# A change to a kernel

A Trainium2 kernel in raw Bass. Each change is traced through the code before it is run; then its result is given, and at the end why.

## The inputs

From the reference program:

~~~python
D_MODEL = 1024
BATCH = 1
SEQ = 256
DEPTH = 2
N_A_LAYERS = DEPTH // 2
N_B_LAYERS = DEPTH - N_A_LAYERS
N_DENSE = (DEPTH + 1) // 2
N_MOE = DEPTH // 2
RMS_EPS = 1e-6
A_HEADS = 4
A_INNER = D_MODEL
A_HEAD_DIM = A_INNER // A_HEADS
A_CONV = 4
A_CHUNK = 64
B_HEADS = 16
B_HEAD_DIM = D_MODEL // B_HEADS
B_KV_GROUPS = 4
B_REP = B_HEADS // B_KV_GROUPS
CMP_LEN = 32
CMP_STRIDE = 16
CMP_HIDDEN = 256
SEL_BLOCK = 64
SEL_TOPN = 16
WINDOW = 512
NSA_Q_BLOCK = 32
FORCED_SCORE = 1e4
FFN_DENSE = 2816
N_EXPERTS = 8
TOP_K = 2
FFN_EXPERT = 3584
FFN_TOKEN_BLOCK = 128
kernel_name = "yoco_mlstm_nsa_moe_block"
_drawn_inputs = setup_inputs
def setup_inputs(seed: int = 0) -> dict:
    key = jax.random.key(seed)
    ks = jax.random.split(key, 24)
    f32 = jnp.float32
    def nrm(k, shape, s):
        return jax.random.normal(k, shape, f32) * s
    D = D_MODEL
    HD = B_HEADS * B_HEAD_DIM
    GD = B_KV_GROUPS * B_HEAD_DIM
    i_bias = nrm(ks[4], (N_A_LAYERS, A_HEADS), 0.1)
    f_bias = jnp.linspace(3.0, 6.0, A_HEADS, dtype=f32)[None, :] + nrm(ks[5], (N_A_LAYERS, A_HEADS), 0.1)
    return {
        "x": nrm(ks[0], (BATCH, SEQ, D), 1.0),
        "norm_mix": 1.0 + nrm(ks[1], (DEPTH, D), 0.02),
        "norm_ffn": 1.0 + nrm(ks[2], (DEPTH, D), 0.02),
        "a_w_in": nrm(ks[3], (N_A_LAYERS, D, 4 * A_INNER + 2 * A_HEADS), D ** -0.5),
        "a_b_gate": jnp.concatenate([i_bias, f_bias], axis=-1),
        "a_conv": nrm(ks[6], (N_A_LAYERS, A_CONV, 2 * A_INNER), A_CONV ** -0.5),
        "a_norm_h": 1.0 + nrm(ks[7], (N_A_LAYERS, A_INNER), 0.02),
        "a_w_out": nrm(ks[8], (N_A_LAYERS, A_INNER, D), A_INNER ** -0.5),
        "norm_kv": 1.0 + nrm(ks[9], (D,), 0.02),
        "b_w_kv": nrm(ks[10], (D, 6 * GD), D ** -0.5),
        "b_cmp_pos": nrm(ks[11], (CMP_LEN, 2, B_HEAD_DIM), 0.02),
        "b_cmp_w1": nrm(ks[12], (2, CMP_LEN * B_HEAD_DIM, CMP_HIDDEN), (CMP_LEN * B_HEAD_DIM) ** -0.5),
        "b_cmp_w2": nrm(ks[13], (2, CMP_HIDDEN, B_HEAD_DIM), CMP_HIDDEN ** -0.5),
        "b_w_q": nrm(ks[14], (N_B_LAYERS, D, HD + 3 * B_HEADS), D ** -0.5),
        "b_b_gate": nrm(ks[15], (N_B_LAYERS, 3 * B_HEADS), 0.02),
        "b_w_out": nrm(ks[16], (N_B_LAYERS, HD, D), HD ** -0.5),
        "f_w_gu": nrm(ks[17], (N_DENSE, D, 2 * FFN_DENSE), D ** -0.5),
        "f_w_down": nrm(ks[18], (N_DENSE, FFN_DENSE, D), FFN_DENSE ** -0.5),
        "m_router": nrm(ks[19], (N_MOE, D, N_EXPERTS), D ** -0.5),
        "m_w_gu": nrm(ks[20], (N_MOE, N_EXPERTS, D, 2 * FFN_EXPERT), D ** -0.5),
        "m_w_down": nrm(ks[21], (N_MOE, N_EXPERTS, FFN_EXPERT, D), FFN_EXPERT ** -0.5),
        "norm_final": 1.0 + nrm(ks[22], (D,), 0.02),
    }
def setup_inputs(seed=0):
    import zlib
    import numpy as np
    out = dict(_drawn_inputs(seed))
    spreads = {}
    factors = {'norm_kv': 2.724, 'b_cmp_pos': 3.321, 'b_b_gate': 5.025, 'norm_final': 2.824}
    for name, (base, spread) in spreads.items():
        noise = np.random.default_rng([zlib.crc32(name.encode()), seed]).standard_normal(out[name].shape)
        drawn = base * np.exp(spread * noise) if base else spread * noise
        out[name] = __import__('jax').numpy.asarray(drawn.astype(out[name].dtype))
    for name, factor in factors.items():
        out[name] = (out[name] * factor).astype(out[name].dtype)
    return out
~~~

## The kernel

This version passes the check below. Parts that the changes do not touch are left out, as marked.

~~~python
import concourse.bass as bass
from concourse import mybir
from contextlib import ExitStack
P = 128
D, T = 1024, 256
NT, KD = T // P, D // P
HA, DA = 4, 256
HB, DB, G, R = 16, 64, 4, 4
NC_, CL, CS = 15, 32, 16
CH = 256
FD, NE, FE = 2816, 8, 3584
EPS = 1e-6
# ... lines 13 to 15 left out
SLOT = 2048
# ... lines 17 to 20 left out
CAP_B = 64
# ... lines 22 to 24 left out
AHEAD = 3
SC = 4
TURN = 4
C_GAIN = 0
C_CONV = C_GAIN + 56
# ... lines 30 to 35 left out
C_END = C_WS + KD * WS
def trunk(nc, x, packed, wts, moe, norm_ffn1, norm_final, out):
    F32, FR, I32 = mybir.dt.float32, mybir.dt.float32r, mybir.dt.int32
# ... lines 39 to 42 left out
    def sb(name, shape, dt=F32, at=None):
        size = 4
        for n in shape[1:]:
            size *= n
        if at is None:
            at = edge[0]
            edge[0] = (at + size + 31) // 32 * 32
        return nc.alloc_sbuf_tensor_at(name, list(shape), dt, offset=at), at
    raw, raw_at = sb("raw", [P, RAW, SLOT])
    w_hi, _ = sb("w_hi", [P, SPLIT, SLOT], FR)
    w_lo, _ = sb("w_lo", [P, RAW, SLOT], FR, raw_at)
    xs, _ = sb("xs", [P, NT, D])
    xn, xn_at = sb("xn", [P, NT, D])
    ht_hi, ht_at = sb("ht_hi", [P, KD, T], FR)
    ht_lo, _ = sb("ht_lo", [P, KD, T], FR)
    at_hi, a0 = sb("at_hi", [P, 22 * T], FR)
    at_lo, _ = sb("at_lo", [P, 22 * T], FR)
    arena_end = edge[0]
    sg, sg_at = sb("sg", [P, NT, 512])
    av, _ = sb("av", [P, NT, 512])
    pk, pk_at = sb("pk", [P, C_END])
    ws_hi, _ = sb("ws_hi", [P, KD, WS + NE], FR)
    ws_lo, _ = sb("ws_lo", [P, KD, WS], FR)
# ... lines 66 to 72 stand in the diff
    qk, _ = sb("qk", [P, 16, T], F32, o); o += 16 * T * 4
    va, _ = sb("va", [P, NT, HA, DA + 1], F32, o); o += NT * HA * (DA + 1) * 4
    og, _ = sb("og", [P, NT, D], F32, o); o += NT * D * 4
    wd, _ = sb("wd", [P, HA, 384], F32, o); o += HA * 384 * 4
    pd, _ = sb("pd", [P, 2, 384], F32, o); o += 2 * 384 * 4
# ... lines 78 to 86 stand in the diff
    xf, _ = sb("xf", [P, XW], F32, o); o += (XW * 4 + 31) // 32 * 32
    hidt, _ = sb("hidt", [P, 2, 2, G * NC_], F32, o); o += 4 * G * NC_ * 4
    vbd, _ = sb("vbd", [P, G, R * DB], F32, o); o += G * R * DB * 4
    dat, _ = sb("dat", [P, NT, T], F32, o); o += NT * T * 4
    att, _ = sb("att", [P, 2, 2, 32], F32, o); o += 128 * 4
    gat, _ = sb("gat", [P, NT, 48], F32, o); o += 96 * 4
    coef, _ = sb("coef", [P, 2, 32], F32, o); o += 64 * 4
    assert o <= arena_end, (o, arena_end)
    xc_hi, _ = sb("xc_hi", [P, XW], FR, ct_at)
# ... lines 96 to 102 stand in the diff
    junk, _ = sb("junk", [P, NT, D], F32, a0)
    pct, _ = sb("pct", [P, NT, 512], F32, xn_at)
    rows_g, _ = sb("rows_g", [P, D], F32, xn_at)
    y_hi, _ = sb("y_hi", [P, D], FR, xn_at)
    y_lo, _ = sb("y_lo", [P, D], FR, xn_at + D * 4)
    g1b, _ = sb("g1b", [P, D], F32, sg_at)
    gfb, _ = sb("gfb", [P, D], F32, ht_at)
    dcb, dcb_at = sb("dcb", [P, NT, HB, NC_])
    cval, _ = sb("cval", [P, NT, NC_])
    ones, _ = sb("ones", [P, P])
    tri1, _ = sb("tri1", [P, P])
    tri8, _ = sb("tri8", [P, NE, NE])
    at_b, hk_at = sb("at_b", [P, 28 * P], FR)
    selt, _ = sb("selt", [P, 2, 2 * P], FR)
    gcol, _ = sb("gcol", [P, 2])
# ... lines 118 to 123 stand in the diff
    gatej, _ = sb("gatej", [P, NT, COLS])
# ... lines 125 to 138 stand in the diff
        return ctx.enter_context(nc.semaphore(name))
    landed = [sem(f"landed{i}") for i in range(RAW)]
    s_hi, s_lo, s_used, s_hh = sem("hi_ready"), sem("lo_ready"), sem("slot_used"), sem("half_hi_ready")
# ... lines 142 to 160 left out
    s_g, s_silu, s_u, s_mul = sem("gate_half"), sem("silu_done"), sem("up_half"), sem("act_done")
    s_tp, s_tph, s_tpl = sem("act_transposed"), sem("at_hi_ready"), sem("at_lo_ready")
    s_kva, s_kvd = sem("kv_copied_act"), sem("kv_copied_dve")
# ... lines 164 to 170 stand in the diff
    s_as, s_ab, s_ae = sem("att_scores"), sem("att_biased"), sem("att_exp")
    s_cf, s_sca, s_scd = sem("coefficients_ready"), sem("att_scaled_act"), sem("att_scaled_dve")
    s_at, s_atc, s_av = sem("att_transposed"), sem("att_t_copied"), sem("att_out")
# ... lines 174 to 186 left out
    Q_SLOT = (57, 58, 63, 64)
# ... lines 188 to 190 left out
        ring = {id(raw): RAW, id(w_lo): RAW}.get(id(buf), SPLIT)
        return buf[:, n % ring, :].rearrange("p (a b) -> p a b", b=b)
# ... lines 193 to 198 stand in the diff
        return B[s % 3][:, b * 256:b * 256 + 256] if s else B[6 + b][:, 0:256]
    def num_banks(h):
# ... lines 201 to 208 left out
    def column(job):
        return slice(job, job + 1) if isinstance(job, int) else bass.ds(job, 1)
# ... lines 211 to 257 left out
    def _(pool):
        n = [0]
        g = nc.gpsimd
        def step(ins):
            n[0] += 1
            ins.then_inc(s_pc, 1)
            pool.wait_ge(s_pc, n[0])
        step(g.memset(ident[:], 0.0))
        step(g.affine_select(out=ident[:], in_=ident[:], compare_op=ALU.not_equal, fill=1.0, base=0,
                             pattern=[[-1, P]], channel_multiplier=1))
# ... lines 268 to 272 left out
        step(g.affine_select(out=nsel[:], in_=nsel[:], compare_op=ALU.not_equal, fill=-1.0, base=0,
                             pattern=[[-1, HA], [0, P]], channel_multiplier=1))
        step(g.memset(tri_mask[:], 0.0))
        step(g.affine_select(out=tri_mask[:, 0:P], in_=tri_mask[:, 0:P], compare_op=ALU.is_ge, fill=NEG,
                             base=0, pattern=[[1, P]], channel_multiplier=-1))
# ... lines 278 to 292 left out
        for t in range(NT):
# ... lines 294 to 300 left out
            step(g.affine_select(out=cval[:, t, :], in_=cval[:, t, :], compare_op=ALU.is_ge, fill=0.0,
                                 base=t * P - (CL - 1), pattern=[[-CS, NC_]], channel_multiplier=1))
        step(g.memset(tri1[:], 1.0))
        step(g.affine_select(out=tri1[:], in_=tri1[:], compare_op=ALU.is_gt, fill=0.0, base=0,
                             pattern=[[1, P]], channel_multiplier=-1))
        step(g.memset(tri8[:], 1.0))
        step(g.affine_select(out=tri8[:], in_=tri8[:], compare_op=ALU.is_gt, fill=0.0, base=0,
                             pattern=[[1, NE], [-1, NE]], channel_multiplier=0))
# ... lines 309 to 319 left out
        step(g.memset(fold[:], 0.0))
        for first in (0, CAP_B):
# ... lines 322 to 328 stand in the diff
        norm_tile(3, 0)
        pool.wait_ge(s_sq, NT * 3 + 2)
# ... lines 331 to 334 left out
        g.tensor_tensor(hg_lo[:, 0, :], xn[:, 0, :], hg_hi[:, 0, :].bitcast(F32), ALU.subtract).then_inc(s_hgl, 1)
        norm_rstd(4)
    @block.scalar
    def _(act):
        a = nc.scalar.activation
        done = [0]
        def split_to(m):
            while done[0] <= min(m, N0 - 1 + TURN):
                n = done[0]
                act.wait_ge(landed[n % RAW], 16 * (n // RAW + 1))
                if n >= SPLIT:
                    act.wait_ge(s_used, n - SPLIT + 1)
                a(w_hi[:, n % SPLIT, :], raw[:, n % RAW, :], ACT.Copy).then_inc(s_hi, 1)
                done[0] += 1
        def split_half(n, second):
# ... lines 350 to 353 left out
            a(w_hi[:, n % SPLIT, w], raw[:, n % RAW, w], ACT.Copy).then_inc(s_hi if second else s_hh, 1)
# ... lines 355 to 365 left out
        def tile_high(t, gain, base, banks, pairs=range(4)):
            for b in pairs:
                act.wait_ge(s_xt, base + 4 * t + b + 1)
                for k in (2 * b, 2 * b + 1):
                    ins = a(ht_hi[:, k, t * P:(t + 1) * P], B[banks[b]][:, (k % 2) * P:(k % 2 + 1) * P], ACT.Copy,
                            scale=pk[:, C_GAIN + 8 * gain + k:C_GAIN + 8 * gain + k + 1])
                ins.then_inc(s_hth, 1)
        def ht_high(p, gain, base, dst=ht_hi, banks=(0, 1, 2, 3)):
            for b in range(4):
# ... lines 375 to 377 left out
                for k in (2 * b, 2 * b + 1):
                    a(dst[:, k, :], B[banks[b]][:, (k % 2) * 256:(k % 2) * 256 + 256], ACT.Copy,
                      scale=pk[:, C_GAIN + 8 * gain + k:C_GAIN + 8 * gain + k + 1]).then_inc(s_hth, 1)
# ... lines 381 to 384 left out
        a(ws_hi[:, :, 0:WS], pk[:, C_WS:C_END].rearrange("p (k n) -> p k n", k=KD), ACT.Copy).then_inc(s_wshi, 1)
        def softplus():
            act.wait_ge(s_lnx, 1)
            a(rows[:, 2, :], rows[:, 2, :], ACT.Exp, scale=-1.0).then_inc(s_ac, 1)
            act.wait_ge(s_ac, 1)
            a(rows[:, 2, :], rows[:, 2, :], ACT.Ln, bias=consts[0:4, 1:2]).then_inc(s_lnd, 1)
        def em_rows():
            act.wait_ge(s_rows, 1)
            a(rows[:, 7, :], rows[:, 6, :], ACT.Exp, scale=-1.0).then_inc(s_rows, 1)
            act.wait_ge(s_cols, 1)
            a(small[:, 16:32], B[5][:, 0:16], ACT.Copy).then_inc(s_colc, 1)
        for s in range(8):
            split_to(s + AHEAD)
            act.wait_ge(s_used, QK0 + s + 1)
            for b in (0, 1):
                blk = 2 * s + b
                a(qk[:, blk, :], conv_bank(s, b)[:, 0:T], ACT.Copy,
                  scale=pk[:, C_CONV + 4 * blk + 3:C_CONV + 4 * blk + 4]).then_inc(s_qka, 1)
# ... lines 403 to 412 left out
        for c in range(2):
            split_to(V0 + 2 * c + 1 + AHEAD)
            for t in range(NT):
                tile_ready(act, s_v, c, t, V0 + 2 * c + 1)
                a(va[:, t, 2 * c:2 * c + 2, 0:DA], B[2 + t - 2 * c][:, :].rearrange("p (h d) -> p h d", h=2),
                  ACT.Copy).then_inc(s_vc, 1)
# ... lines 419 to 422 left out
        def head_out(h):
            act.wait_ge(s_den, h + 1)
            for t in range(NT):
                a(xn[:, t, h * DA:(h + 1) * DA], num_banks(h)[t][:, 0:DA], ACT.Copy,
                  scale=stats[:, 52 + t:53 + t]).then_inc(s_hs, 1)
# ... lines 428 to 452 left out
        def act_high(bank, dst, n):
            act.wait_ge(s_tp, n)
            a(dst, bank, ACT.Copy).then_inc(s_tph, 1)
# ... lines 456 to 458 left out
        for c in range(6):
# ... lines 460 to 462 left out
            for t in range(NT):
# ... lines 464 to 467 left out
                a(sg[:, t, 0:width], B[t][:, 0:width], ACT.Silu, scale=stats[:, 6 + t:7 + t]).then_inc(s_silu, 1)
            if c:
                dense_high(c - 1)
            split_to(n + (3 if c < 5 else 1) + AHEAD)
        dense_high(5)
        split_to(KV0 - 1 + AHEAD)
# ... lines 474 to 476 left out
        for i in range(4):
            split_to(KV0 + i + AHEAD)
            act.wait_ge(s_used, KV0 + i + 1)
            bank = B[4 + i % 2]
            lower = bank[0:64, :].rearrange("p (b t) -> p b t", b=2)
            if i < 2:
# ... lines 483 to 490 stand in the diff
                a(xc_hi[:], xf[:], ACT.Copy).then_inc(s_xch, 1)
# ... lines 492 to 499 stand in the diff
            split_to(W10 + 2 * c + 1 + AHEAD)
            act.wait_ge(s_used, W10 + 2 * c + 2)
            a(hid[:, c, :], B[6 + c][0:G * NC_, 0:CH], ACT.Silu).then_inc(s_hid, 1)
        act.wait_ge(s_sf, 1)
        a(sc[0:WS, 2, 0:T], B[2][0:WS, 0:T], ACT.Copy).then_inc(s_sfc, 1)
        q_copied(2)
        act.wait_ge(s_hidt, 1)
        a(hidt[:].rearrange("p c h n -> p (c h n)"), B[4][:, 0:4 * G * NC_], ACT.Copy).then_inc(s_hidc, 1)
        act.wait_ge(s_ngb, 2)
# ... lines 509 to 518 stand in the diff
        split_to(BO0 + 1)
        def v_copied(i):
            act.wait_ge(s_used, VV0 + i + 1)
            a(vv[:, :, i, :], B[4 + i][:, :].rearrange("p (t d) -> p t d", t=2), ACT.Copy).then_inc(s_kva, 2)
        def cmp_exp(t):
            act.wait_ge(s_cb, t + 1)
            a(pc[:, :, 0:NC_], pc[:, :, 0:NC_], ACT.Exp).then_inc(s_ce, 1)
        def cmp_t(t):
            act.wait_ge(s_ct, t + 1)
            a(pct[:, cmp_tile(t), :], B[7][:, :], ACT.Copy).then_inc(s_ctc, 1)
        def head_exp(n):
            lk = P * (head(n)[0] + 1)
            act.wait_ge(s_ab, n + 1)
            for b in range(2):
                v = sc[:, n % SC, b * lk:(b + 1) * lk]
                a(v, v, ACT.Exp, bias=att[:, 0, b, n:n + 1], accum_out=att[:, 1, b, n:n + 1]).then_inc(s_ae, 1)
        def head_t(n):
# ... lines 536 to 540 left out
            a(ptg[grp % 2][:, 0:blocks, n % R, :], B[(3, 6)[n % 2]][:, 0:blocks * P].rearrange("p (b q) -> p b q", b=blocks),
              ACT.Copy).then_inc(s_atc, 1)
        def group_high(grp):
            t, g = ORDER[grp]
            act.wait_ge(s_av, grp + 1)
            for odd in range(2):
                a(ht_hi[64 * odd:64 * odd + 64, 2 * g:2 * g + 2, t * P:(t + 1) * P],
                  B[4 + grp % 2][0:64, :].rearrange("p (k o q) -> p o k q", k=2, o=2)[:, odd, :, :],
                  ACT.Copy).then_inc(s_aoh, 1)
        head_exp(0)
        for n in range(2 * HB):
            first = sc[:, n % SC, 0:P * (head(n)[0] + 1)]
            act.wait_ge(s_cf, n + 1)
            a(first, first, ACT.Copy, scale=coef[:, 0, n:n + 1]).then_inc(s_sca, 1)
# ... lines 555 to 574 left out
        def gained_high(t):
            act.wait_ge(s_hgx, t + 1)
            a(hg_hi[:, t, :], xn[:, t, :], ACT.Copy).then_inc(s_hgh, 1)
# ... lines 578 to 590 left out
        def gathered_rows(h, bank, n):
            act.wait_ge(s_ga, n + h + 1)
            a(rows_g[:, h * 512:(h + 1) * 512], bank[:, :], ACT.Copy).then_inc(s_gr, 1)
        def gathered_high(h, bank, n, kind):
            first, width = (0, P) if kind == 0 else (4, CAP_B)
            act.wait_ge(s_gt, n + h + 1)
            a(ht_hi[:, first + 2 * h:first + 2 * h + 2, :].rearrange("p k (o t) -> p (k o) t", o=2)[:, :, 0:width],
              bank[:, :].rearrange("p (k t) -> p k t", k=4)[:, :, 0:width], ACT.Copy).then_inc(s_gah, 1)
        def places_copied(job, k):
            act.wait_ge(s_gs, job + 1)
            a(gcol[:, k:k + 1], B[6][:, 2 * P:2 * P + 1], ACT.Copy).then_inc(s_gc, 1)
            a(selt[:, k, :], B[6][:, 0:2 * P], ACT.Copy).then_inc(s_sgc, 1)
# ... lines 603 to 607 left out
        def phase(i, first, up, up_plus, down, gather, gather_job):
# ... lines 609 to 611 left out
            def split(m):
                while nxt[0] <= m and (up is not None or nxt[0] < length):
# ... lines 614 to 616 left out
                    a(w_hi[:, n % SPLIT, :], raw[:, n % RAW, :], ACT.Copy).then_inc(s_hi, 1)
                    nxt[0] += 1
            def used(m):
                act.wait_ge(s_used, i * (2 * JOB_SLOTS) + (first + m + 1))
            def high_a(c, plus):
                act.wait_ge(s_tp, (i + plus) * 7 + (11 + c + 1))
                a(at_hi[:, 4 * c * P:(4 * c + 4) * P], B[4 + c % 2][:, :], ACT.Copy).then_inc(s_tph, 1)
            def silu_b(c, plus):
                act.wait_ge(s_bt, (i + plus) * 7 + (c + 1))
                a(sgt[:, c % 2, :], B[4 + c % 2][:, 0:4 * CAP_B], ACT.Silu).then_inc(s_bsilu, 1)
            def high_b(c, plus):
                act.wait_ge(s_bact, (i + plus) * 7 + (c + 1))
                a(at_b[:, 4 * c * P:(4 * c + 4) * P].rearrange("p (k t) -> p k t", k=4)[:, :, 0:CAP_B],
                  avt[:, c % 2, :].rearrange("p (k t) -> p k t", k=4), ACT.Copy).then_inc(s_bhi, 1)
            for m in range(DOWN_SLOTS):
# ... lines 632 to 649 left out
                elif h == 0:
# ... lines 651 to 656 left out
                    a(sg[:, c % 2, :], B[0][:, :], ACT.Copy).then_inc(s_bg, 1)
# ... lines 658 to 661 left out
                else:
                    split(last + AHEAD)
                    used(last)
                    a(av[:, c % 2, :], B[1][:, :], ACT.Copy).then_inc(s_bu, 1)
# ... lines 666 to 678 left out
            if down is not None:
                act.wait_ge(s_gc, i * 2 + (down + 1))
                for h in range(2):
# ... lines 682 to 685 left out
                    a(y_hi[:, h * 512:(h + 1) * 512], B[2 + h][:, :], ACT.Copy, scale=gcol[:, down:down + 1]).then_inc(s_yh, 1)
# ... lines 687 to 703 left out
    def _(dve):
        v = nc.vector
        done, ch = [0], [0]
        def split_to(m):
            while done[0] <= min(m, N0 - 1 + TURN):
                n = done[0]
                dve.wait_ge(s_hi, n + 1)
                v.tensor_tensor(w_lo[:, n % RAW, :], raw[:, n % RAW, :], w_hi[:, n % SPLIT, :].bitcast(F32),
                                ALU.subtract).then_inc(s_lo, 1)
                done[0] += 1
# ... lines 714 to 720 left out
        def step(ins):
            ch[0] += 1
            ins.then_inc(s_dc, 1)
            dve.wait_ge(s_dc, ch[0])
        def normed_tile(i, t):
            dve.wait_ge(s_rstd, NT * i + t + 1)
            v.tensor_scalar(xn[:, t, :], xs[:, t, :], stats[:, 4 * i + 2 + t:4 * i + 3 + t], None,
                            ALU.mult).then_inc(s_xn, 1)
# ... lines 729 to 731 left out
        def tile_low(p, t, gain, banks, pairs=range(4)):
# ... lines 733 to 740 left out
        def ht_low(p, gain, hi=ht_hi, lo=ht_lo, banks=(0, 1, 2, 3), pairs=range(4)):
            for b in pairs:
                dve.wait_ge(s_hth, 8 * p + 2 * b + 2)
                for k in (2 * b, 2 * b + 1):
                    v.scalar_tensor_tensor(lo[:, k, :], B[banks[b]][:, (k % 2) * 256:(k % 2) * 256 + 256],
                                           pk[:, C_GAIN + 8 * gain + k:C_GAIN + 8 * gain + k + 1],
                                           hi[:, k, :].bitcast(F32), ALU.mult, ALU.subtract).then_inc(s_htl, 1)
# ... lines 748 to 759 left out
        first = slice(0, SLOT // 2), slice(SLOT // 2, SLOT)
        v.tensor_tensor(w_lo[:, 0, first[0]], raw[:, 0, first[0]], w_hi[:, 0, first[0]].bitcast(F32), ALU.subtract).then_inc(s_half0, 1)
        ht_low(0, 0, pairs=(0, 1))
        v.tensor_tensor(w_lo[:, 0, first[1]], raw[:, 0, first[1]], w_hi[:, 0, first[1]].bitcast(F32), ALU.subtract).then_inc(s_lo, 1)
        done[0] += 1
        ht_low(0, 0, pairs=(2, 3))
        dve.wait_ge(s_wshi, 1)
        small_weights = pk[:, C_WS:C_END].rearrange("p (k n) -> p k n", k=KD)
        v.tensor_tensor(ws_lo[:], small_weights, ws_hi[:, :, 0:WS].bitcast(F32), ALU.subtract).then_inc(s_wslo, 1)
        def gate_rows():
# ... lines 770 to 772 left out
            v.scalar_tensor_tensor(rows[:, 2, :], rows[:, 1, :], -1.0, rows[:, 1, :], ALU.mult, ALU.max).then_inc(s_lnx, 1)
            dve.wait_ge(s_lnx, 1)
            step(v.tensor_scalar(rows[:, 1, :], rows[:, 1, :], 0.0, None, ALU.min))
        def gate_scans():
# ... lines 777 to 782 left out
            v.tensor_tensor(rows[:, 6, :], rows[:, 3, :], rows[:, 5, :], ALU.add).then_inc(s_rows, 1)
# ... lines 784 to 802 left out
        v.tensor_tensor(ws_hi[:, :, WS:WS + NE], small_weights[:, :, 64:64 + NE], ws_hi[:, :, 64:64 + NE].bitcast(F32),
                        ALU.subtract).then_inc(s_wslo, 1)
# ... lines 805 to 811 left out
        def weighted(h):
# ... lines 813 to 816 left out
            v.scalar_tensor_tensor(pd[:, h % 2, :], B[4 + h % 2][:, 0:384], DA ** -0.5, wd[:, h, :],
                                   ALU.mult, ALU.mult).then_inc(s_p, 1)
# ... lines 819 to 860 left out
        def dense_low(c):
            for b in range(2 if c < 5 else 1):
                dve.wait_ge(s_tph, 2 * c + b + 1)
                dst = slice((4 * c + 2 * b) * T, (4 * c + 2 * b + 2) * T)
                v.tensor_tensor(at_lo[:, dst], B[4 + b][:, :], at_hi[:, dst].bitcast(F32), ALU.subtract).then_inc(s_tpl, 1)
        for c in range(6):
# ... lines 867 to 872 left out
            for t in range(NT):
# ... lines 874 to 877 left out
                v.scalar_tensor_tensor(av[:, t, 0:width], B[2 + t][:, 0:width], stats[:, 6 + t:7 + t], sg[:, t, 0:width],
                                       ALU.mult, ALU.mult).then_inc(s_mul, 1)
# ... lines 880 to 885 left out
        def token_blocks():
            for c in range(2):
                dve.wait_ge(s_kva, 2 * c + 2)
                dve.wait_ge(s_kvd, 2 * c + 2)
                dst = xf[:, 960 * c:960 * c + 960].rearrange("p (j n) -> p j n", j=16)
                for g in range(G):
                    src = ct[:, c, g, :]
                    blocks = bass.AP(src.tensor, src.offset, [list(src.ap[0]), [2, 16], [CS, NC_]])
                    pos = pk[:, C_POS + 16 * c:C_POS + 16 * c + 16].rearrange("p (j o) -> p j o", o=1).broadcast_to([P, 16, NC_])
                    ins = v.tensor_tensor(dst[:, :, g * NC_:(g + 1) * NC_], blocks, pos, ALU.add)
                    if g == G - 1:
# ... lines 897 to 901 left out
        for i in range(4):
            split_to(KV0 + i + AHEAD)
            dve.wait_ge(s_used, KV0 + i + 1)
            upper = B[4 + i % 2][64:128, :].rearrange("p (b t) -> p b t", b=2)
            if i < 2:
# ... lines 907 to 919 stand in the diff
                            B[2][:, T:T + 2 * WS].rearrange("p (t n) -> p t n", t=2)[:, :, col:col + 24],
                            pk[:, C_BG + 24 * n:C_BG + 24 * n + 24].rearrange("p (o n) -> p o n", o=1)
                            .broadcast_to([P, 2, 24]), ALU.add).then_inc(s_ngb, 1)
        dve.wait_ge(s_nge, 1)
# ... lines 924 to 929 stand in the diff
            if t:
                dve.wait_ge(s_ct, t)
            p = pc[:, :, 0:NC_]
            step(v.tensor_tensor(p, B[7][:, :].rearrange("p (h n) -> p h n", n=32)[:, :, 0:NC_], dcb[:, cmp_tile(t), :, :], ALU.add))
            step(v.tensor_reduce(cmx[:, 0, :], p, AX.X, ALU.max))
            v.tensor_tensor(p, p, cmx[:, 0, :].rearrange("p (h o) -> p h o", o=1).broadcast_to([P, HB, NC_]),
                            ALU.subtract).then_inc(s_cb, 1)
        def cmp_sums(t):
            dve.wait_ge(s_ce, t + 1)
            p = pc[:, :, 0:NC_]
            step(v.tensor_tensor(p, p, cval[:, cmp_tile(t), :].rearrange("p (o n) -> p o n", o=1).broadcast_to([P, HB, NC_]),
                                 ALU.mult))
            step(v.tensor_reduce(cmx[:, 1, :], p, AX.X, ALU.add))
        def cmp_probs(t):
            p = pc[:, :, 0:NC_]
            step(v.tensor_scalar(cmx[:, 1, :], cmx[:, 1, :], 1e-30, None, ALU.max))
            step(v.reciprocal(cmx[:, 1, :], cmx[:, 1, :]))
            gv = gat[:, cmp_tile(t), :].rearrange("p (h b) -> p h b", b=3)
            step(v.tensor_tensor(cmx[:, 1, :], cmx[:, 1, :], gv[:, :, 0], ALU.mult))
            v.tensor_tensor(p, p, cmx[:, 1, :].rearrange("p (h o) -> p h o", o=1).broadcast_to([P, HB, NC_]),
                            ALU.mult).then_inc(s_cp, 1)
        def head_bias(n):
            t, h = head(n)
            lk = P * (t + 1)
            dve.wait_ge(s_as, n + 1)
# ... lines 955 to 962 left out
        def head_scale(n):
            t, h = head(n)
            lk = P * (t + 1)
            dve.wait_ge(s_ae, 2 * n + 2)
            step(v.reciprocal(coef[:, :, n:n + 1], att[:, 1, :, n:n + 1]))
            v.tensor_tensor(coef[:, :, n:n + 1], coef[:, :, n:n + 1],
                            gat[:, t, 3 * h + 1:3 * h + 3].rearrange("p (b o) -> p b o", o=1), ALU.mult).then_inc(s_cf, 1)
            dve.wait_ge(s_cf, n + 1)
            last = sc[:, n % SC, lk:2 * lk]
            v.tensor_scalar(last, last, coef[:, 1, n:n + 1], None, ALU.mult).then_inc(s_scd, 1)
        def group_low(grp):
            t, g = ORDER[grp]
            dve.wait_ge(s_aoh, 2 * grp + 2)
            for odd in range(2):
                dst = (slice(64 * odd, 64 * odd + 64), slice(2 * g, 2 * g + 2), slice(t * P, (t + 1) * P))
                v.tensor_tensor(ht_lo[dst], B[4 + grp % 2][0:64, :].rearrange("p (k o q) -> p o k q", k=2, o=2)[:, odd, :, :],
                                ht_hi[dst].bitcast(F32), ALU.subtract).then_inc(s_aol, 1)
# ... lines 980 to 1000 left out
        def gained_low(t):
            dve.wait_ge(s_hgh, t + 1)
            v.tensor_tensor(hg_lo[:, t, :], xn[:, t, :], hg_hi[:, t, :].bitcast(F32), ALU.subtract).then_inc(s_hgl, 1)
        def gained(t):
            dve.wait_ge(s_rstd, NT * 3 + t + 1)
            dve.wait_ge(s_g1b, 16)
            v.scalar_tensor_tensor(xn[:, t, :], xs[:, t, :], stats[:, 14 + t:15 + t], g1b[:], ALU.mult, ALU.mult).then_inc(s_hgx, 1)
# ... lines 1008 to 1036 left out
        v.tensor_tensor(r[1], L, r[4][:, :, 0:1].broadcast_to([P, NT, NE]), ALU.subtract).then_inc(s_le, 1)
# ... lines 1038 to 1071 left out
        def job_tables(part):
# ... lines 1073 to 1089 left out
            elif part == 3:
                v.tensor_scalar(large, order, 4.5, None, ALU.is_gt).then_inc(s_dc, 1)
                v.tensor_scalar(number, order, 2.0, -1.0, ALU.mult, ALU.add).then_inc(s_dc, 1)
# ... lines 1093 to 1108 left out
            elif part == 7:
                row = rt[:, 14:16, :].rearrange("p a b -> p (a b)")
# ... lines 1111 to 1113 left out
                v.tensor_scalar(row[0:1, 0:1], rank[0:1, NE - 1:NE], float(PAIRS - 1), None, ALU.add).then_inc(s_dc, 1)
                v.tensor_reduce(row[0:1, 1:1 + NE], names[:, 0:NE, :], AX.X, ALU.add).then_inc(s_dc, 1)
                ch[0] += 2
                step(v.tensor_reduce(row[0:1, 1 + NE:1 + NE + 8:2], names[:, NE:12, :], AX.X, ALU.add))
                v.tensor_copy(tab[0:1, 0:32], row[0:1, 0:32]).then_inc(s_tab, 1)
# ... lines 1119 to 1131 left out
        def gathered_low(h, bank, n, kind):
            dve.wait_ge(s_gah, n + h + 1)
            if kind == 0:
                v.tensor_tensor(ht_lo[:, 2 * h:2 * h + 2, :].rearrange("p k t -> p (k t)"), bank[:, :],
                                ht_hi[:, 2 * h:2 * h + 2, :].rearrange("p k t -> p (k t)").bitcast(F32),
                                ALU.subtract).then_inc(s_gal, 1)
            else:
                both = ht_hi[:, 4 + 2 * h:6 + 2 * h, :].rearrange("p k (o t) -> p (k o) t", o=2)
                v.tensor_tensor(both[:, :, CAP_B:P], bank[:, :].rearrange("p (k t) -> p k t", k=4)[:, :, CAP_B:P],
                                both[:, :, 0:CAP_B].bitcast(F32), ALU.subtract).then_inc(s_gal, 1)
# ... lines 1142 to 1261 left out
    def _(pe):
        mm = nc.tensor.matmul
# ... lines 1264 to 1310 left out
        def wide(n, b, banks, kt0, nkt, first, last, sem_, hi=hth, lo=htl, fresh=None):
# ... lines 1312 to 1321 left out
        def down(n, banks, kt0, first, last, hi=hth, lo=htl, fresh=None):
# ... lines 1323 to 1334 left out
        def down_two(n, banks, kt0, first, last, turns, fresh=None):
            for t in range(NT):
                for half in range(2):
                    for s in range(2):
# ... lines 1339 to 1343 left out
                        for k in range(2):
                            kt = kt0 + 2 * s + k
# ... lines 1346 to 1409 left out
        def numerator(h):
# ... lines 1411 to 1420 left out
            mm(n1[:, 0:DA + 1], p[:, T:384], va[:, 1, h, :], start=False, stop=True).then_inc(s_num, 1)
# ... lines 1422 to 1439 left out
        def first_gates():
            for t in range(NT):
                for half in range(2):
                    wait_slot(FF0 + half)
                    for k in range(4):
                        kt = 4 * half + k
# ... lines 1446 to 1494 left out
        for i in range(4):
            if i >= 2:
                pe.wait_ge(s_kva, 2 * (i - 1))
                pe.wait_ge(s_kvd, 2 * (i - 1))
            features(KV0 + i, B[4 + i % 2], None if i else 3, hk_hi, hk_lo)
        pe.wait_ge(s_htl, 40)
        for i in range(2):
            features(Q_SLOT[i], B[i])
        for c in range(2):
            if c == 0:
                pe.wait_ge(s_xf, 3)
            for half in range(2):
                n = W10 + 2 * c + half
                wait_slot(n)
                for j in range(8):
                    jj = 8 * half + j
                    at = 960 * c + 60 * jj
                    ins = mm3(B[6 + c][0:XM, 0:CH], xc_hi[:, at:at + XM], xc_lo[:, at:at + XM],
# ... lines 1513 to 1531 stand in the diff
        for top in (0, 64):
            for hb in range(2):
                mm(B[5][top:top + 64, 0:G * NC_], w2[:, 0, hb, :], hidt[:, 0, hb, :], start=hb == 0, stop=hb == 1)
        for g in range(G):
            for hb in range(2):
# ... lines 1537 to 1543 stand in the diff
            for k in range(KD):
                ins = mm3(B[4 + i][:, t * 256:(t + 1) * 256], hk_hi[:, k, t * P:(t + 1) * P], hk_lo[:, k, t * P:(t + 1) * P],
# ... lines 1546 to 1556 stand in the diff
            for g in range(G):
                ins = nc.tensor.transpose(B[7][:, g * P:(g + 1) * P],
                                          pc[:, g * R:(g + 1) * R, :].rearrange("p h n -> p (h n)"), ident[:])
            ins.then_inc(s_ct, 1)
# ... lines 1561 to 1571 stand in the diff
            pe.wait_ge(s_scd, n + 1)
            if n >= 2:
                pe.wait_ge(s_atc, n - 1)
# ... lines 1575 to 1577 left out
        def group_part(grp, j):
            t, g = ORDER[grp]
            if j == 0:
                pe.wait_ge(s_atc, R * (grp + 1))
                pe.wait_ge(s_ctc, 1 if t == FIRST_T else 2)
                pe.wait_ge(s_kva, 12)
# ... lines 1584 to 1586 left out
            if j < 2 * (t + 1):
                b, k = divmod(j, t + 1)
                mm(bank[0:64, :], vv[:, k, b, g * DB:(g + 1) * DB], ptg[grp % 2][:, j, :, :]
                   .rearrange("p r q -> p (r q)"), start=j == 0, stop=False)
            ins = mm(bank[0:64, j * P:(j + 1) * P], vbd[:, g, j * DB:(j + 1) * DB], pct[:, t, g * P:(g + 1) * P],
# ... lines 1592 to 1602 stand in the diff
            if n + 3 < 2 * HB:
                head_scores(n + 3)
            if n > R:
                group_part((n - 1) // R - 1, (n - 1) % R)
# ... lines 1607 to 1613 stand in the diff
            if n in (3, 11):
                cmp_transpose(n // 11)
        group_part(2 * G - 2, R - 1)
        def heads_ready(k):
            pe.wait_ge(s_aol, 2 * (1 + max(ORDER.index((t, k)) for t in range(NT))))
        for k in range(2):
            heads_ready(k)
            down(BO0 + k, (0, 1, 2, 7), 2 * k, k == 0, False)
            if k == 0:
                for j in range(R):
                    group_part(2 * G - 1, j)
# ... lines 1625 to 1629 left out
        def logits(t, ks):
            for k in ks:
                fresh_tile(5, t, k)
                at = 2 * NE * t
# ... lines 1634 to 1640 left out
        logits(1, range(KD)).then_inc(s_lg, 1)
        pe.wait_ge(s_selm, 1)
        mm(B[1][:, 0:2 * NE], tri1[:], rt[:, 5, :], start=True, stop=True)
        mm(B[1][:, 2 * NE:4 * NE], ones[:], rt[:, 5, :], start=True, stop=True).then_inc(s_rank, 1)
# ... lines 1645 to 1676 left out
        def down_part(i, n, d, kind):
# ... lines 1678 to 1682 left out
            for half in range(2):
                for k in range(2):
                    kk = 2 * d + k
                    block, w = slice(kk * P, (kk + 1) * P), slice(half * 512, half * 512 + 512)
                    first, last = d == 0 and k == 0, d == 13 and k == 1
# ... lines 1688 to 1708 left out
        def phase(i, first, up, up_plus, down, gather_at, gather_job, following):
# ... lines 1710 to 1720 left out
            def folded(c):
# ... lines 1722 to 1727 left out
                for half, src in enumerate((sg, av)):
                    for j in range(4):
                        to = (4 * half + j) * CAP_B
# ... lines 1731 to 1788 left out
            for n, b in enumerate((6, 7, 1, 5)):
# ... lines 1790 to 1793 left out
                mm(B[b][:, :], sel, y_lo[:, half * 512:(half + 1) * 512], start=False, stop=True).then_inc(s_scat, 1)
# ... lines 1795 to 1871 left out
~~~

## The check

Each version is built for the chip and then run in the instruction-level simulator with its race detector on. The run must end, and the outputs must be finite and agree with the reference within bounds. A version can fail by a data race, a semaphore race, a deadlock, NaN or inf, wrong values, a read of memory that it has not written, or a refusal by the build. The simulator fills memory that was never written with NaN and refuses most reads of bytes that still belong to an earlier tile.

## Change 1, to the kernel above

~~~diff
--- before.py
+++ after.py
@@ -66,7 +66,7 @@
     ident, _ = sb("ident", [P, P])
     tri_mask, tri_at = sb("tri_mask", [P, T])
     small, small_at = sb("small", [P, 512])
-    sel_oh, _ = sb("sel_oh", [P, NT, P], FR)
+    sel_oh, sel_at = sb("sel_oh", [P, NT, P], FR)
     slot_iota, _ = sb("slot_iota", [P, P])
     rows, _ = sb("rows", [4, 8, T], F32, sg_at)
     o = a0
@@ -78,9 +78,9 @@
     nsel, _ = sb("nsel", [4, HA, P], F32, o); o += HA * P * 4
     assert o <= arena_end
     o = a0
-    kt, _ = sb("kt", [P, 2, G, T], F32, o); o += 2 * G * T * 4
+    kt_hi, _ = sb("kt_hi", [P, 2, G, T], FR, o); o += 2 * G * T * 4
     vv, _ = sb("vv", [P, NT, 2, G * DB], F32, o); o += NT * 2 * G * DB * 4
-    qt, _ = sb("qt", [P, 8, T], F32, o); o += 8 * T * 4
+    q_first, _ = sb("q_first", [P, 8, T], FR, o); o += 8 * T * 4
     ct_at = o
     ct, _ = sb("ct", [P, 2, G, T], F32, o); o += 2 * G * T * 4
     xf_at = o
@@ -96,7 +96,6 @@
     xc_lo, _ = sb("xc_lo", [P, XW], FR, sg_at)
     hid, _ = sb("hid", [G * NC_, 2, CH], F32, small_at)
     sc, _ = sb("sc", [P, SC, 512], F32, xf_at)
-    ptg = [sb("pt_even", [P, 4, R, P], F32, sg_at)[0], sb("pt_odd", [P, 4, R, P], F32, ct_at)[0]]
     pc, _ = sb("pc", [P, HB, 32], F32, small_at)
     hg_hi, _ = sb("hg_hi", [P, NT, D], FR, a0 + 28 * P * 4)
     hg_lo, _ = sb("hg_lo", [P, NT, D], FR, a0 + 22 * T * 4 + 28 * P * 4)
@@ -118,6 +117,11 @@
     hk_hi, _ = sb("hk_hi", [P, KD, T], FR, hk_at)
     hk_lo, _ = sb("hk_lo", [P, KD, T], FR, hk_at + KD * T * 4)
     assert KD * T * 8 <= (28 + 4) * P * 4
+    ptg = [sb("pt_even", [P, 4, R, P], F32, sg_at)[0], sb("pt_odd", [P, 4, R, P], F32, hk_at + KD * T * 4)[0]]
+    q_last, _ = sb("q_last", [P, 8, T], FR, ct_at)
+    kt_lo = [[sb(f"kt_lo{b}{g}", [P, T], FR, at)[0] for g, at in enumerate(row)]
+             for b, row in enumerate(([xn_at + 4096 + 1024 * g for g in range(4)],
+                                      [sel_at, tri_at, pk_at + 1856, pk_at + 2880]))]
     iot, _ = sb("iot", [P, NE])
     tab, _ = sb("tab", [1, 32], I32)
     posj, _ = sb("posj", [P, NT, COLS])
@@ -125,14 +129,15 @@
     consts, _ = sb("consts", [P, 4])
     stats, _ = sb("stats", [P, 64])
     cmx, _ = sb("cmx", [P, 2, HB])
-    kc, _ = sb("kc", [P, G, 48])
+    kc_hi, _ = sb("kc_hi", [P, G, 16], FR)
+    kc_lo, _ = sb("kc_lo", [P, G, 16], FR)
     big8, _ = sb("big8", [P, 2, NT * NE * NE], F32, dcb_at)
     rt, _ = sb("rt", [P, 16, NT * NE])
     picks, _ = sb("picks", [P, 12, NE], F32, dcb_at)
     pwork, _ = sb("pwork", [P, NT, 8, NE], F32, dcb_at + 12 * NE * 4)
     sgt, _ = sb("sgt", [P, 2, 4 * CAP_B], F32, pk_at)
     avt, _ = sb("avt", [P, 2, 4 * CAP_B], F32, pk_at + 8 * CAP_B * 4)
-    fold, _ = sb("fold", [P, CAP_B], F32, tri_at)
+    fold, _ = sb("fold", [P, CAP_B])
     assert edge[0] <= nc.sbuf_usable_end, edge[0]
     B = [ctx.enter_context(nc.psum_tensor(f"bank{i}", [P, 512], F32)) for i in range(8)]
     def sem(name):
@@ -164,7 +169,7 @@
     s_xf, s_xch = sem("blocks_ready"), sem("blocks_hi")
     s_hid, s_hidt, s_hidc = sem("hidden_ready"), sem("hidden_transposed"), sem("hidden_t_copied")
     s_w2, s_kc = sem("compressed"), sem("compressed_copied")
-    s_qc = sem("q_copied")
+    s_qc, s_ql, s_kl, s_kcl = sem("q_hi_ready"), sem("q_lo_ready"), sem("k_lo_ready"), sem("compressed_lo_ready")
     s_ng, s_ngb, s_nge = sem("nsa_gates"), sem("nsa_gates_biased"), sem("nsa_gates_exp")
     s_cs, s_cb, s_ce, s_cp = sem("cmp_scores"), sem("cmp_biased"), sem("cmp_exp"), sem("cmp_probs")
     s_ct, s_ctc = sem("cmp_transposed"), sem("cmp_t_copied")
@@ -193,6 +198,11 @@
     def head(n):
         t, g = ORDER[n // R]
         return t, R * g + n % R
+    def query(h):
+        return (q_first, q_last)[h // 8][:, h % 8, :]
+    def queries(i, odd, rows):
+        first = 4 * (i % 2) + odd
+        return (q_first, q_last)[i // 2][rows, first:first + 3:2, :]
     def cmp_tile(i):
         return FIRST_T if i == 0 else 1 - FIRST_T
     def conv_bank(s, b):
@@ -322,7 +332,6 @@
             step(g.affine_select(out=fold[:], in_=fold[:], compare_op=ALU.not_equal, fill=1.0, base=-first,
                                  pattern=[[-1, CAP_B]], channel_multiplier=1))
         step(g.memset(xf[:, XW - 12:XW], 0.0))
-        step(g.memset(kc[:], 0.0))
         g.memset(vbd[:], 0.0).then_inc(s_const, 1)
         pool.wait_ge(s_hidt, 1)
         g.memset(pc[:], 0.0).then_inc(s_const, 1)
@@ -483,8 +492,8 @@
                 a(ct[0:64, i, 0::2, :], lower, ACT.Copy).then_inc(s_kva, 1)
                 a(ct[64:128, i, 0::2, 0:T - 1], lower[:, :, 1:T], ACT.Copy).then_inc(s_kva, 1)
             else:
-                a(kt[0:64, i - 2, 0::2, :], lower, ACT.Copy).then_inc(s_kva, 1)
-                a(kt[64:128, i - 2, 0::2, :], lower, ACT.Copy).then_inc(s_kva, 1)
+                a(kt_hi[0:64, i - 2, 0::2, :], lower, ACT.Copy).then_inc(s_kva, 1)
+                a(kt_hi[64:128, i - 2, 0::2, :], lower, ACT.Copy).then_inc(s_kva, 1)
             if i == 2:
                 act.wait_ge(s_xf, 2)
                 act.wait_ge(s_const, 3)
@@ -492,8 +501,9 @@
         def q_copied(i):
             split_to(Q_SLOT[i] + AHEAD)
             act.wait_ge(s_used, Q_SLOT[i] + 1)
-            a(qt[:, 2 * i:2 * i + 2, :], B[i % 2][:, :].rearrange("p (b t) -> p b t", b=2), ACT.Copy,
-              scale=DB ** -0.5).then_inc(s_qc, 1)
+            for odd in range(2):
+                a(queries(i, odd, slice(0, 64)), B[i % 2][64 * odd:64 * odd + 64, :].rearrange("p (b t) -> p b t", b=2), ACT.Copy,
+                  scale=DB ** -0.5).then_inc(s_qc, 1)
         q_copied(0)
         q_copied(1)
         for c in range(2):
@@ -509,10 +519,7 @@
         a(gat[:].rearrange("p t n -> p (t n)"), gat[:].rearrange("p t n -> p (t n)"), ACT.Exp, scale=-1.0).then_inc(s_nge, 1)
         q_copied(3)
         act.wait_ge(s_w2, 1)
-        for odd in range(2):
-            rows_ = slice(64 * odd, 64 * odd + 64)
-            a(kc[rows_, :, 32 * odd:32 * odd + NC_], B[5][rows_, 0:G * NC_].rearrange("p (g n) -> p g n", g=G),
-              ACT.Copy).then_inc(s_kc, 1)
+        a(kc_hi[:, :, 0:NC_], B[5][:, 0:G * NC_].rearrange("p (g n) -> p g n", g=G), ACT.Copy).then_inc(s_kc, 1)
         for r in range(R):
             a(vbd[32 * r:32 * r + NC_, :, r * DB:(r + 1) * DB],
               B[6][0:NC_, 0:G * DB].rearrange("p (g d) -> p g d", g=G), ACT.Copy).then_inc(s_kc, 1)
@@ -907,13 +914,29 @@
                 v.tensor_copy(ct[0:64, i, 1::2, :], upper).then_inc(s_kvd, 1)
                 v.tensor_copy(ct[64:128, i, 1::2, 0:T - 1], upper[:, :, 1:T]).then_inc(s_kvd, 1)
             else:
-                v.tensor_copy(kt[0:64, i - 2, 1::2, :], upper).then_inc(s_kvd, 1)
-                v.tensor_copy(kt[64:128, i - 2, 1::2, :], upper).then_inc(s_kvd, 1)
+                v.tensor_copy(kt_hi[0:64, i - 2, 1::2, :], upper).then_inc(s_kvd, 1)
+                v.tensor_copy(kt_hi[64:128, i - 2, 1::2, :], upper).then_inc(s_kvd, 1)
+                dve.wait_ge(s_kva, 2 * i + 2)
+                dve.wait_ge(s_kvd, 2 * i + 2)
+                for g in range(G):
+                    rows_ = slice(64 * (g % 2), 64 * (g % 2) + 64)
+                    v.tensor_tensor(kt_lo[i - 2][g][0:64, :], B[4 + i % 2][rows_, (g // 2) * T:(g // 2 + 1) * T],
+                                    kt_hi[rows_, i - 2, g, :].bitcast(F32), ALU.subtract).then_inc(s_kl, 1)
             if i == 1:
                 token_blocks()
         dve.wait_ge(s_xch, 1)
         v.tensor_tensor(xc_lo[:], xf[:], xc_hi[:].bitcast(F32), ALU.subtract).then_inc(s_xf, 1)
+        def q_low(i):
+            for odd in range(2):
+                dve.wait_ge(s_qc, 2 * i + odd + 1)
+                v.scalar_tensor_tensor(queries(i, odd, slice(64, 128)),
+                                       B[i % 2][64 * odd:64 * odd + 64, :].rearrange("p (b t) -> p b t", b=2), DB ** -0.5,
+                                       queries(i, odd, slice(0, 64)).bitcast(F32), ALU.mult, ALU.subtract).then_inc(s_ql, 1)
+        for i in range(2):
+            split_to(Q_SLOT[i] + AHEAD)
+            q_low(i)
         split_to(Q_SLOT[2] + AHEAD)
+        q_low(2)
         dve.wait_ge(s_ng, 1)
         for n, col in enumerate((8, 36)):
             v.tensor_tensor(gat[:, :, 24 * n:24 * n + 24],
@@ -924,6 +947,10 @@
         g96 = gat[:].rearrange("p t n -> p (t n)")
         step(v.tensor_scalar(g96, g96, 1.0, None, ALU.add))
         step(v.reciprocal(g96, g96))
+        q_low(3)
+        dve.wait_ge(s_kc, 1)
+        v.tensor_tensor(kc_lo[0:64, :, 0:NC_], B[5][0:64, 0:G * NC_].rearrange("p (g n) -> p g n", g=G),
+                        kc_hi[0:64, :, 0:NC_].bitcast(F32), ALU.subtract).then_inc(s_kcl, 1)
         split_to(BO0 + 1)
         def cmp_bias(t):
             dve.wait_ge(s_cs, t + 1)
@@ -1513,19 +1540,22 @@
                               weights(w_hi, n, CH)[:, j, :], weights(w_lo, n, CH)[:, j, :], jj == 0, jj == 15)
                 ins.then_inc(s_used, 1)
         small_features(B[2]).then_inc(s_sf, 1)
-        pe.wait_ge(s_qc, 1)
+        pe.wait_ge(s_qc, 2)
+        pe.wait_ge(s_ql, 2)
         features(Q_SLOT[2], B[0])
         pe.wait_ge(s_sfc, 1)
         small_tokens(B[2], sc[0:WS, 2, 0:T]).then_inc(s_ng, 1)
         pe.wait_ge(s_hid, 2)
         pe.wait_ge(s_kva, 8)
         pe.wait_ge(s_kvd, 8)
+        pe.wait_ge(s_kl, 8)
         for c in range(2):
             for hb in range(2):
                 ins = nc.tensor.transpose(B[4][:, (2 * c + hb) * 60:(2 * c + hb) * 60 + 60],
                                           hid[:, c, hb * P:(hb + 1) * P], ident[0:G * NC_, 0:G * NC_])
         ins.then_inc(s_hidt, 1)
-        pe.wait_ge(s_qc, 2)
+        pe.wait_ge(s_qc, 4)
+        pe.wait_ge(s_ql, 4)
         features(Q_SLOT[3], B[1])
         pe.wait_ge(s_hidc, 1)
         w2 = pk[:, C_W2:C_W2 + 256].rearrange("p (c h d) -> p c h d", c=2, h=2)
@@ -1537,7 +1567,8 @@
                 ins = mm(B[6][0:NC_, g * DB:(g + 1) * DB], hidt[:, 1, hb, g * NC_:(g + 1) * NC_], w2[:, 1, hb, :],
                          start=hb == 0, stop=hb == 1)
         ins.then_inc(s_w2, 1)
-        pe.wait_ge(s_kc, 6)
+        pe.wait_ge(s_kc, 5)
+        pe.wait_ge(s_kcl, 1)
         def values(i, t):
             n = VV0 + i
             wait_slot(n)
@@ -1546,11 +1577,13 @@
                           weights(w_hi, n, 256)[:, k, :], weights(w_lo, n, 256)[:, k, :], k == 0, k == KD - 1)
             if t == NT - 1:
                 ins.then_inc(s_used, 1)
-        def cmp_scores(t, pairs):
-            for pair in pairs:
-                ins = mm(B[7][:, pair * 64:pair * 64 + 48], qt[:, pair, cmp_tile(t) * P:(cmp_tile(t) + 1) * P],
-                         kc[:, 2 * pair // R, :], start=True, stop=True)
-            if pairs[-1] == HB // 2 - 1:
+        def cmp_scores(t, heads):
+            tile = slice(cmp_tile(t) * P, (cmp_tile(t) + 1) * P)
+            for h in heads:
+                to = B[7][:, h * 32:h * 32 + 16]
+                mm(to, query(h)[:, tile], kc_hi[:, h // R, :], start=True, stop=False)
+                ins = mm(to, query(h)[0:64, tile], kc_lo[0:64, h // R, :], start=False, stop=True)
+            if heads[-1] == HB - 1:
                 ins.then_inc(s_cs, 1)
         def cmp_transpose(t):
             pe.wait_ge(s_cp, t + 1)
@@ -1561,11 +1594,14 @@
         def head_scores(n):
             t, h = head(n)
             lk = P * (t + 1)
-            lo = 64 * (h % 2)
+            tile, g = slice(t * P, (t + 1) * P), h // R
             if n >= 3:
                 pe.wait_ge(s_ab, n - 2)
-            mm(B[n % 3][:, 0:2 * lk], qt[lo:lo + 64, h // 2, t * P:(t + 1) * P], kt[lo:lo + 64, :, h // R, 0:lk],
-               start=True, stop=True).then_inc(s_as, 1)
+            mm(B[n % 3][:, 0:2 * lk], query(h)[:, tile], kt_hi[:, :, g, 0:lk], start=True, stop=False)
+            for b in range(2):
+                ins = mm(B[n % 3][:, b * lk:(b + 1) * lk], query(h)[0:64, tile], kt_lo[b][g][0:64, 0:lk],
+                         start=False, stop=b == 1)
+            ins.then_inc(s_as, 1)
         def head_transpose(n):
             blocks = 2 * (head(n)[0] + 1)
             pe.wait_ge(s_sca, n + 1)
@@ -1592,11 +1628,12 @@
                      start=False, stop=j == R - 1)
             if j == R - 1:
                 ins.then_inc(s_av, 1)
-        pe.wait_ge(s_qc, 4)
+        pe.wait_ge(s_qc, 8)
+        pe.wait_ge(s_ql, 8)
         pe.wait_ge(s_ngb, 2)
         for n in range(3):
             head_scores(n)
-        cmp_scores(0, range(HB // 2))
+        cmp_scores(0, range(HB))
         for t in range(NT):
             values(0, t)
         for n in range(2 * HB):
@@ -1607,7 +1644,7 @@
             if n == 5:
                 pe.wait_ge(s_ctc, 1)
             if n in (5, 6):
-                cmp_scores(1, range(4 * (n - 5), 4 * (n - 5) + 4))
+                cmp_scores(1, range(8 * (n - 5), 8 * (n - 5) + 8))
             head_transpose(n)
             if n < 2:
                 values(1, n)
~~~

### Trace

1. Hunks in order.
   - `sel_oh` exposes `sel_at`.
   - `kt`/`qt` become `kt_hi`/`q_first` (FR), with the same sizes.
   - `ptg[1]` moves from `ct_at` to the `hk_lo` bytes; `q_last` takes `ct_at`; eight `kt_lo` tiles alias `xn`, `sel_oh`, `tri_mask` and `pk`.
   - `kc` [P,G,48] becomes `kc_hi` and `kc_lo` [P,G,16] (FR); `fold` gets its own bytes.
   - Semaphores `s_ql`, `s_kl`, `s_kcl` are added, with helpers `query` and `queries`.
   - Pool drops `memset(kc)`.
   - ACT writes `kt_hi`, two query halves per slot, and one `kc_hi` copy.
   - DVE writes `kt_lo`, the low queries and `kc_lo`.
   - PE waits change; `cmp_scores` goes per head in B[7]; `head_scores` becomes three matmuls in B[n % 3].

2. Space. `kc` took 768 bytes per partition; `kc_hi` and `kc_lo` take 256 each, and `fold` adds 256. The sum is unchanged, so `edge[0]` does not grow.

3. Query layout. Slot i gives heads 4i to 4i+3; block b, half `odd`, is head 4i+2b+odd. `queries` selects `first` and `first+2` with `first = 4*(i%2)+odd`, which is 4(i%2)+2b+odd. For i=3, odd=1 it selects 5 and 7 of `q_last`, heads 13 and 15. `query(h)` uses `h // 8` and `h % 8`, so they agree. Rows 0:64 hold the high part and 64:128 the low part. `kt_hi` holds k in both halves, so the first matmul gives (q_hi+q_lo)·k_hi and the second adds q_hi·k_lo. The arithmetic is sound.

4. Operand legality. Each new DVE operation has one PSUM input and one SBUF input, so it keeps to one tensor input from PSUM, as the Trainium skill's PSUM page requires. Low queries write partitions 64:128 from PSUM 0 or 64 and SBUF 0. There is no pair of SBUF inputs in different quadrants.

5. `kt_lo` ordering. At i=2 ACT brings `s_kva` to 6 and DVE brings `s_kvd` to 6; DVE waits for 2·2+2=6 on both. At i=3 both are 8. ACT makes its two copies before `act.wait_ge(s_xf, 2)`, so no cycle arises. B[4] and B[5] are reused by PE only behind `pe.wait_ge(s_kl, 8)`, which equals 2·4 increments.

6. `kt_lo` aliases. The `xn` tiles lie at bytes 4096 to 8191, while `pct` ends at 4096. The `pk` tiles cover bytes 1856 to 3903, floats 464 to 975; `C_WS` and its neighbours are left out, so whether position, gate or `w2` constants are spared cannot be settled from print. `tri_mask` already gave its bytes to `fold` before; the wait ahead of that write and the body of `head_bias` are left out. Nothing printed shows a clash.

7. Does `q_last` overwrite live bytes? `ct_at` also holds `xc_hi`. ACT waits `s_used` for `W10 + 2 * c + 2` at c=1 and then `s_sf` before `q_copied(2)`, so the last reader is finished. DVE's low rows come after `s_qc` 5 and 6. This closes.

8. Does `pt_odd` overwrite `hk_lo` too early? `values(0,t)` precedes the loop and `values(1,n)` runs for n<2. Group 1 begins at head 4, whose transpose is issued after those matmuls. The Trainium skill's TensorE page says matmuls complete in program order. The wait inside `head_t` is left out, but a copy needs the transpose of head 4, which follows `values(1,1)`.

9. Can the new waits deadlock? DVE splits through slot 60 before `q_low(0)`; ACT needs slot 57 used, which PE can do with that. `q_low(1)` needs slot 58, already split. PE asks `s_qc` 2 and `s_ql` 2 before Q2 rewrites B[0], then 4 and 4 before Q3 rewrites B[1]; the counts are two per slot. `q_low(2)` needs slot 63, within DVE's split through 66. `q_low(3)` needs slot 64. `s_kc` is now 1+4=5, matching `pe.wait_ge(s_kc, 5)`; DVE waits for the first of them. Final counts are 8 and 8. No cycle is visible.

10. PSUM flags. In `head_scores` the first matmul starts over 2·lk columns and the two later ones add on disjoint column ranges: for t=1, 0:256 and 256:512. In `cmp_scores` each start clears bits of all B[7], but the preceding head's second matmul is already issued and nothing returns to its columns. The numbers survive.

11. Who writes all bytes of `kc_hi`? The writer is `a(kc_hi[:, :, 0:NC_], B[5][:, 0:G * NC_]...`, with `NC_ = 15`: columns 0 to 14 of each group. `kc_lo` is likewise written at `kc_lo[0:64, :, 0:NC_]`. The readers are `kc_hi[:, h // R, :]` and `kc_lo[0:64, h // R, :]`, which take 16 columns. Column 15 of every group is read by the first trip, h=0, and by every trip through h=15.

12. Is column 15 filled elsewhere? The old `step(g.memset(kc[:], 0.0))` covered the spare columns; it is deleted and no new memset names `kc_hi` or `kc_lo`. Both names are new, so unchanged left-out lines cannot write them by name. Both come from `sb` without `at`, so they have fresh bytes, and no printed alias is placed over them. Column 15 was therefore never written and is filled with NaN.

13. Does the NaN reach a result? The output is `B[7][:, h*32 : h*32+16]`, so NaN could land only in column 15 of each 32. `cmp_bias` takes `[:, :, 0:NC_]`, columns 0 to 14, and a matmul column depends only on the same moving column. Hence the final values would not be poisoned. The read itself is still a read of unwritten memory. The check names the former as a failure.

14. Weighing. The semaphore counts, aliases and bank reuse that are printed close; the `pk` constant offsets remain unseen. The fault of step 12 is met on every schedule, at the first `cmp_scores(0, range(HB))`, and does not depend on timing. The forecast is a refusal over unwritten bytes in column 15 of `kc_hi`, met before `kc_lo`; a report phrased as NaN in the score bank is the nearest alternative, and a pass is possible only if the unread column is tolerated.

Verdict before the run: it reads memory that it has not written, or goes out of bounds (chance of passing: 14 in 100).

### Result

The version read memory that it had not written, or went out of bounds.

~~~text
RuntimeError: Attempt to read data for sbuf tensor kc_hi_128 (id: 85) accessed memory that's partially uninitialized
~~~

## Trying a fix

Steps 11 and 12 found this fault. The message's `kc_hi_128` is the `kc_hi` of those steps, and "partially uninitialized" is its column 15 in group 0, which the first matmul, h = 0, reads. The repair must give column 15 a written value in `kc_hi` and `kc_lo`, keeping the 16-column matmuls.

~~~diff
--- before.py
+++ after.py
@@ -520,4 +520,5 @@
         q_copied(3)
         act.wait_ge(s_w2, 1)
+        a(kc_hi[:, :, NC_:16], B[5][:, 0:G * NC_].rearrange("p (g n) -> p g n", g=G)[:, :, 0:1], ACT.Copy)
         a(kc_hi[:, :, 0:NC_], B[5][:, 0:G * NC_].rearrange("p (g n) -> p g n", g=G), ACT.Copy).then_inc(s_kc, 1)
         for r in range(R):
@@ -950,4 +951,6 @@
         q_low(3)
         dve.wait_ge(s_kc, 1)
+        v.tensor_tensor(kc_lo[0:64, :, NC_:16], B[5][0:64, 0:G * NC_].rearrange("p (g n) -> p g n", g=G)[:, :, 0:1],
+                        kc_hi[0:64, :, NC_:16].bitcast(F32), ALU.subtract)
         v.tensor_tensor(kc_lo[0:64, :, 0:NC_], B[5][0:64, 0:G * NC_].rearrange("p (g n) -> p g n", g=G),
                         kc_hi[0:64, :, 0:NC_].bitcast(F32), ALU.subtract).then_inc(s_kcl, 1)
~~~

Column 15 now repeats column 0 of its group, as a high part and its remainder, and `cmp_bias` never takes it. Each added write precedes an instruction of the same engine that carries the increment, the pattern `tile_high` already uses, so `s_kc` stays 5 and `s_kcl` stays 1. No space is added. The remaining risk is a second fault hidden behind this one: the `pk` or `tri_mask` bytes under `kt_lo`, whose other uses are partly left out. Chance of passing: 83 in 100.

The patched version passed the check.

The patched version passed in the simulator and was not run on a chip. It cures the fault: both tensors' column 15 is now written, with no wait and no count changed. The text before the try says "The repair must give column 15 a written value"; narrowing both reads to `0:NC_` was not tried here. The `kc_lo` write was not tested alone. No printed overlap or part of the change is given up.

## Why change 1 failed

The rule comes from the check: a matmul's whole operand must have been written, even where one column of its product is discarded. Before the change `step(g.memset(kc[:], 0.0))` protected these reads, since it wrote the columns that the later copies left out.

On a chip, column 15 would hold stale bits. They reach only column 15 of each 32 in `B[7]`, since an output column depends on its own moving column, and `cmp_bias` takes `0:NC_`. From the code, only the checker objects; no chip run shows this.

The trace in hindsight. Steps 11 and 12 decided it, and step 13 correctly confined the effect to discarded score columns.

One sentence of step 11 is false as written: the trip for head h reads column 15 of group `h // R` alone, so h = 0 reads only that of group 0, and each group's is read by its own four heads. The forecast does not depend on it.

Step 6 rested on left-out offsets and on the left-out body of `head_bias`, and step 8 on the left-out wait in `head_t`. The patched version keeps those aliases and waits, so its simulator pass shows no clash for the run checked there; it proves nothing about the chip. The same holds for the query counts of step 9. The hole in `kc_lo` that step 14 ranks second is also filled in the patched version.

To carry over. When a padded tensor is replaced by new ones and its clearing memset is removed, compare the written columns of each new tensor with the columns that every instruction reads, even where the extra output is thrown away.
